# Multi-window pooling encoder layer with expert-choice mixture-of-experts feed-forward

A Trainium2 kernel in raw Bass, and a series of changes to it. Each change is traced through the code, then its result is given.

The kernel runs in raw engine blocks ordered only by semaphores. It first walks 19 overlapping 128-row token tiles through normalisation, banded pooling and router projection, storing `h_acc` and `u_rows`. The vector and tensor engines then search, two bits a trip over `PAIRS` = 15 trips, for each expert's affinity threshold, and `find_slots` turns prefix sums in `bank` into slot numbers. For each of 16 experts, `pick` builds one-hot columns in `picks`, `make_list` multiplies them with `vals` to list the 258 chosen tokens, GpSimd gathers their rows, and the tensor engine applies gate, up and down weights split into high and low parts. Tensors of the early phases are closed before the expert tensors are allocated, so the two groups share SBUF bytes, and semaphore counts keep the old readers ahead of the new writers.

## The inputs

The reference program's inputs, by name, type and shape:

~~~text
x: float32 [1, 2048, 1024]
meta_tokens: float32 [16, 1024]
norm_mix: float32 [1, 1024]
norm_ffn: float32 [1, 1024]
norm_final: float32 [1024]
pool_w: float32 [1, 4, 256, 256]
pool_scale: float32 [1, 1024]
lru_w_in: float32 [0, 1024, 2048]
lru_conv_w: float32 [0, 4, 1024]
lru_conv_b: float32 [0, 1024]
lru_w_gates: float32 [0, 2, 2, 4, 256, 256]
lru_b_gates: float32 [0, 2, 2, 4, 256]
lru_lambda: float32 [0, 2, 1024]
lru_w_out: float32 [0, 1024, 1024]
router_w: float32 [1, 1024, 16]
moe_w_gate: float32 [1, 16, 1024, 2048]
moe_w_up: float32 [1, 16, 1024, 2048]
moe_w_down: float32 [1, 16, 2048, 1024]
~~~

## The kernel

This version passes the check below. Parts that the changes do not touch are left out, as marked.

~~~python
from contextlib import ExitStack
import numpy as np
import concourse.bass as bass
from concourse import mybir
D = 1024
SEQ = 2048
META = 16
T = SEQ + META
NE = 16
CAP = 2 * T // NE
F = 2048
WINDOWS = (2, 4, 8, 16)
G = len(WINDOWS)
GD = D // G
EPS = 1e-6
P = 128
KD = D // P
KF = F // P
HALO = 8
STEP = P - 2 * HALO
NT = -(-(T - 2 * HALO) // STEP)
LAST = T - P
NC24 = 24
NEG_SLOT = -1000.0
SLOT0 = CAP // 2
NBITS = 30
PAIRS = NBITS // 2
TOK_BLOCKS = ((0, 128), (128, 128), (256, CAP - 256))
def tile_start(c):
    return min(STEP * c, LAST)
def tile_valid(c):
    lo = 0 if c == 0 else (HALO if c < NT - 1 else tile_start(NT - 2) + P - HALO - LAST)
    hi = P if c == NT - 1 else P - HALO
    return lo, hi
def constant_columns():
    cols = {}
    at = 0
    for name, n in (("pool", 3 * G * P), ("ident", P), ("tri", P), ("same_expert", P), ("first", NE),
                    ("slots", CAP), ("reset", NE * NT), ("valid", NT), ("valid_m1", NT),
                    ("tok_hi", NT), ("tok_lo", NT), ("worth", 3 * PAIRS), ("offsets", 4 * (PAIRS + 1))):
        cols[name] = (at, at + n)
        at += n
    return cols, at
def constants():
    cols, n = constant_columns()
    a = np.zeros((P, n), np.float32)
    def put(name, v):
        a[:, cols[name][0]:cols[name][1]] = np.asarray(v, np.float32).reshape(P, -1)
# ... lines 49 to 76 left out
    put("tok_lo", tok % 16)
    low = 4.0 ** np.arange(PAIRS - 1, -1, -1)
    put("worth", np.broadcast_to(low[:, None] * [1, 3, 1], (P, PAIRS, 3)))
    put("offsets", np.broadcast_to(np.append(low, 0)[:, None] * [0, 1, 2, 3], (P, PAIRS + 1, 4)))
    return a
def encoder_kernel(nc: bass.Bass, x, meta_tokens, norm_mix, norm_ffn, norm_final, pool_w, pool_scale,
                   router_w, moe_w_gate, moe_w_up, moe_w_down, consts, out):
    f32, f32r = mybir.dt.float32, mybir.dt.float32r
    bf16, i32 = mybir.dt.bfloat16, mybir.dt.int32
    ALU = mybir.AluOpType
    ACT = mybir.ActivationFunctionType
    AX = mybir.AxisListType
    ds = bass.ds
    cols, NCONST = constant_columns()
    POOL_COLS = cols["pool"][1]
    h_acc = nc.dram_tensor("h_acc", [T, D], f32, kind="Internal").ap()
    u_rows = nc.dram_tensor("u_rows", [T, D], f32, kind="Internal").ap()
# ... lines 94 to 97 left out
    ctx = ExitStack()
    with ctx:
        def sb(name, shape, dt, where=ctx):
            return where.enter_context(nc.sbuf_tensor(name, shape, dt))
        def sem(name):
            return ctx.enter_context(nc.semaphore(name))
        raw = sb("raw", [P, 4, 8 * 256], f32)
        w_hi = sb("w_hi", [P, 4, 8, P], f32r)
        w_lo = sb("w_lo", [P, 4, 8, P], f32r)
        ident = sb("ident", [P, P], f32)
        nfin = sb("nfin", [P, D], f32)
        iota = sb("iota", [P, CAP], bf16)
        slot = sb("slot", [P, NE + 1, 20], f32)
        vals = sb("vals", [P, NE + 1, 20, 5], bf16)
        listed = sb("listed", [P, 3, 5], f32)
        picked = sb("picked", [P, 2, NE, NT], bf16)
        tile_cum = sb("tile_cum", [P, 2, NE, NT], f32)
        need = sb("need", [P, NE], f32)
        rank = sb("rank", [P, 2, NE, NT], f32)
        chosen = sb("chosen", [P, NE, NT], f32)
        place = sb("place", [P, NE, NT], f32)
        reset = sb("reset", [P, NE * NT], f32)
        eps = sb("eps", [P, 1], f32)
        carrier = sb("carrier", [P, 2], f32)
        phase12 = ExitStack()
        cst = sb("cst", [P, NCONST], f32, phase12)
        ones = sb("ones", [P, P], f32, phase12)
        ones_b = sb("ones_b", [P, P], bf16, phase12)
        tri_b = sb("tri_b", [P, P], bf16, phase12)
        phase1 = ExitStack()
        pw = sb("pw", [P, KD, GD], f32, phase1)
        pw_hi = sb("pw_hi", [P, KD, GD], f32r, phase1)
        pw_lo = sb("pw_lo", [P, KD, GD], f32r, phase1)
        nmix = sb("nmix", [P, KD], f32, phase1)
        pscale = sb("pscale", [P, D], f32, phase1)
        nffn = sb("nffn", [P, D], f32, phase1)
        rw = sb("rw", [P, KD, NE], f32, phase1)
# ... lines 135 to 144 left out
        phase1.close()
        phase2 = ExitStack()
        lg = sb("lg", [P, NT, NE], f32, phase2)
        peak = sb("peak", [P, NT], f32, phase2)
        total = sb("total", [P, NT], f32, phase2)
        aff = sb("aff", [P, NC24, NE], f32, phase2)
        aff_t = sb("aff_t", [P, 3 * P], f32, phase2)
        above = sb("above", [P, 3, 3 * P], f32, phase2)
        count = sb("count", [P, 3], f32, phase2)
        offsets = sb("offsets", [P, 4 * (PAIRS + 1)], i32, phase2)
        flips = sb("flips", [P, 3], i32, phase2)
        base = sb("base", [P, 1], i32, phase2)
        cand = sb("cand", [P, 4], i32, phase2)
        thr_diag = sb("thr_diag", [P, NE], f32, phase2)
        thr = sb("thr", [P, NE], f32, phase2)
        rest = sb("rest", [P, NT, NE], f32, phase2)
        phase2.close()
        phase12.close()
        idx = sb("idx", [P, 3], i32)
        gates = sb("gates", [P, 3], f32)
        part = sb("part", [P, 3], f32)
        fin = sb("fin", [P, 4, 3], f32)
        idx_now = sb("idx_now", [P, 3], i32)
        gates_now = sb("gates_now", [P, 3], f32)
        picks = sb("picks", [P, 20, CAP], bf16)
        x_hi = sb("x_hi", [P, KD, CAP], f32r)
        x_lo = sb("x_lo", [P, KD, CAP], f32r)
        hid_hi = sb("hid_hi", [P, KF, CAP], f32r)
        hid_lo = sb("hid_lo", [P, KF, CAP], f32r)
        silu = sb("silu", [P, 4, CAP], f32)
        hid = sb("hid", [P, 2, CAP], f32)
# ... lines 176 to 178 left out
        bank = ctx.enter_context(nc.psum_tensor("bank", [P, 8, 512], f32))
        def const(name):
            a, b = cols[name]
            return cst[:, a:b]
        def quarter_view(s, half):
            return raw[:, s, :].rearrange("p (k f) -> p k f", k=8)[:, :, half * P:(half + 1) * P]
        def two_banks(b):
            return bank[:, b:b + 2, :].rearrange("p a b -> p (a b)")
        loaded_pool = sem("loaded_pool")
        loaded_pw = sem("loaded_pw")
        loaded_c = sem("loaded_c")
        loaded_h = [sem(f"loaded_h{s}") for s in range(4)]
        stored_h = [sem(f"stored_h{s}") for s in range(2)]
# ... lines 192 to 218 left out
        aff_t_done = sem("aff_t_done")
        counted = sem("counted")
        summed = sem("summed")
        thr_ready = sem("thr_ready")
        thr_spread = sem("thr_spread")
        picked_done = sem("picked_done")
        vals_done = sem("vals_done")
        prefixed = sem("prefixed")
        split_hi = sem("split_hi")
        split_lo = sem("split_lo")
        picks_done = sem("picks_done")
        listed_ps = sem("listed_ps")
        list_v = sem("list_v")
# ... lines 232 to 238 left out
        silu_done = sem("silu_done")
        hid_done = sem("hid_done")
        hid_hi_done = sem("hid_hi_done")
        hid_lo_done = sem("hid_lo_done")
        y_t_done = sem("y_t_done")
        y_turned = sem("y_turned")
        y_rows_done = sem("y_rows_done")
        scattered = sem("scattered")
        fin_squared = sem("fin_squared")
        fin_rooted = sem("fin_rooted")
        fin_inverted = sem("fin_inverted")
        fin_scaled = sem("fin_scaled")
        fin_loaded = [sem(f"fin_loaded{s}") for s in range(4)]
        fin_stored = [sem(f"fin_stored{s}") for s in range(4)]
        block = ctx.enter_context(nc.Block())
        SMALL = 6
        QE = 48
        NFIN = SEQ // P
        FIRST, TURNS, BODY = 3, 3, 4
        def upto(i0, j, a):
            return i0 + a + 1 + BODY * j
        def turn(i0, j, a, ring):
            return (i0 + a) // ring + 1 + (BODY // ring) * j
        @block.sync
        def _(sp):
            def load_tile(t, s, rows=None):
                src = x2[ds(STEP * t - META, P), :] if rows is None else rows
                sp.dma_start(h_in[:, s, :], src).then_inc(loaded_h[s], 16)
            sp.dma_start(h_in[0:META, 0, :], meta_tokens).then_inc(loaded_h[0], 16)
            sp.dma_start(h_in[META:P, 0, :], x2[0:P - META, :]).then_inc(loaded_h[0], 16)
            sp.dma_start(cst[:, 0:POOL_COLS], consts[:, 0:POOL_COLS]).then_inc(loaded_pool, 16)
            sp.dma_start(pw[:], pool_w[0].rearrange("g (k p) d -> p (g k) d", p=P)).then_inc(loaded_pw, 16)
            sp.dma_start(pscale[:], pool_scale[0].partition_broadcast(P)).then_inc(loaded_pw, 16)
            with nc.allow_non_contiguous_dma(reason="a column of 128 channels per chunk"):
                sp.dma_start(nmix[:], norm_mix[0].rearrange("(k p) -> p k", p=P)).then_inc(loaded_pw, 16)
            load_tile(1, 1)
            load_tile(2, 2)
            sp.dma_start(nffn[:], norm_ffn[0].partition_broadcast(P)).then_inc(loaded_c, 16)
            sp.dma_start(rw[:], router_w[0].rearrange("(k p) e -> p k e", p=P)).then_inc(loaded_c, 16)
            sp.dma_start(ident[:], consts[:, cols["ident"][0]:cols["ident"][1]]).then_inc(loaded_c, 16)
            load_tile(3, 3)
            sp.dma_start(reset[:], consts[:, cols["reset"][0]:cols["reset"][1]]).then_inc(loaded_c, 16)
            sp.dma_start(cst[:, POOL_COLS:], consts[:, POOL_COLS:]).then_inc(loaded_c, 16)
            sp.dma_start(nfin[:], norm_final.partition_broadcast(P)).then_inc(loaded_c, 16)
            def tile_out(i0, j, load=None):
                if isinstance(j, int):
                    lo, hi = tile_valid(i0)
                    row0 = tile_start(i0)
                else:
                    lo, hi = HALO, P - HALO
                    row0 = STEP * i0 + (BODY * STEP) * j
                s = i0 % 2
                sp.wait_ge(mixed, upto(i0, j, 0))
                sp.dma_start(h_acc[ds(row0 + lo, hi - lo), :], h_mid[lo:hi, s, :]).then_inc(stored_h[s], 16)
                if load is not None:
                    load(i0 + 4 + BODY * j, i0 % 4)
                sp.wait_ge(normed, upto(i0, j, 0))
                sp.dma_start(u_rows[ds(row0 + lo, hi - lo), :], u_out[lo:hi, s, :]).then_inc(stored_u[s], 16)
            def load_last_tile(t, s):
                load_tile(t, s, x2[LAST - META:SEQ, :])
            for i in range(FIRST - 1):
                tile_out(i, 0, load_tile)
            with sp.Fori(0, TURNS) as j:
                for r in range(BODY):
                    tile_out(FIRST - 1 + r, j, load_tile)
            def load_piece(view, e, c, s, down=False):
                src = view[e, :, :, c * 256:(c + 1) * 256] if not down else view
                sp.dma_start(raw[:, s, :].rearrange("p (k f) -> p k f", k=8), src).then_inc(loaded_w[s], 16)
            for n, view in enumerate((gate_v, up_v, gate_v, up_v)):
                load_piece(view, 0, n // 2, n)
            for i in range(FIRST - 1 + BODY * TURNS, NT):
                tile_out(i, 0, load_last_tile if i + 4 == NT - 1 else None)
            def gate_up_pieces(e, col, at):
                for n, view in enumerate((gate_v, up_v, gate_v, up_v)):
                    sp.wait_ge(split_lo, at + 2 * n)
                    src = view[ds(e, 1), :, :, ds(col + 256 * (n // 2), 256)]
                    sp.dma_start(raw[:, n, :].rearrange("p (k f) -> p k f", k=8),
                                 src.rearrange("o p k f -> (o p) k f"))\
                      .then_inc(loaded_w[n], 16)
            def expert_pieces(n):
                with sp.Fori(1, 4) as b:
                    gate_up_pieces(n, 512 * b, QE * n + 8 * b - 6)
                for m in range(8):
                    sp.wait_ge(split_lo, QE * n + 32 + 2 * m - 6)
                    src = down_v[ds(n, 1), :, (m % 2) * 8:(m % 2) * 8 + 8, (m // 2) * 256:(m // 2) * 256 + 256]
                    sp.dma_start(raw[:, m % 4, :].rearrange("p (k f) -> p k f", k=8),
                                 src.rearrange("o p k f -> (o p) k f"))\
                      .then_inc(loaded_w[m % 4], 16)
# ... lines 327 to 335 left out
            def load_final(r, s):
                sp.dma_start(raw[:, s, 0:D], h_acc[ds(512 * r + META + P * s, P), :]).then_inc(fin_loaded[s], 16)
            def store_final(r, s):
                sp.wait_ge(fin_scaled, 4 * r + s + 1)
                sp.dma_start(out[0, ds(512 * r + P * s, P), :], raw[:, s, D:2 * D]).then_inc(fin_stored[s], 16)
# ... lines 341 to 351 left out
        def _(pool):
# ... lines 353 to 358 left out
            nc.gpsimd.memset(listed[:], 0.0).then_inc(setup_p, 1)
            pool.wait_ge(loaded_c, 16 * SMALL)
            nc.gpsimd.tensor_copy(tri_b[:], const("tri")).then_inc(setup_p, 1)
            nc.gpsimd.tensor_copy(iota[:], const("slots")).then_inc(setup_p, 1)
            pool.wait_ge(setup_p, 7)
            for k, name in enumerate(("tok_hi", "tok_lo")):
                nc.gpsimd.tensor_copy(vals[:, 0:NE, 0:NT, k],
                                      const(name).unsqueeze(1).broadcast_to([P, NE, NT])).then_inc(vals_done, 1)
            def carry_wait():
                nc.gpsimd.tensor_tensor(carrier[:, 0:1], carrier[:, 1:2], carrier[:, 1:2], ALU.mult)\
                  .then_inc(carrier_set, 1)
            def gather():
                for b, (_, n) in enumerate(TOK_BLOCKS):
                    pool.indirect_dma_start(x_rows[0:n, b, :], None, u_rows,
                                            bass.IndirectOffsetOnAxis(ap=idx[0:n, b:b + 1], axis=0))\
                        .then_inc(gathered, 16)
# ... lines 375 to 380 left out
            for k in range(3):
                dst = vals[:, 0:NE, 0:NT, 2 + k].rearrange("p e c -> p c e")
                nc.gpsimd.tensor_copy(dst, src).then_inc(vals_done, 1)
                if k < 2:
                    pool.wait_ge(vals_done, 3 + 2 * k)
                    nc.gpsimd.tensor_tensor(rest[:], src, dst, ALU.subtract).then_inc(vals_done, 1)
                    pool.wait_ge(vals_done, 4 + 2 * k)
                    src = rest[:]
            for s in range(2):
# ... lines 390 to 394 left out
            with pool.Fori(0, NE) as n:
# ... lines 396 to 399 left out
                gather()
                pool.wait_ge(y_rows_done, 6 * n + 6)
                pool.wait_ge(list_kept, 2 * n + 2)
                pool.wait_ge(carrier_set, 2 * n + 2)
# ... lines 404 to 410 left out
        def _(act):
            def root(dst, src, done):
                nc.scalar.activation(dst, src, ACT.Sqrt, bias=eps[:, 0:1], scale=1.0 / D).then_inc(done, 1)
            nc.scalar.preload_act_table(ACT.Sqrt)
            act.wait_ge(setup_v, 1)
            def square_in(i0, j, a):
                s = (i0 + a) % 4
                act.wait_ge(loaded_h[s], 16 * turn(i0, j, a, 4) + (16 if s == 0 else 0))
                if upto(i0, 0, a - 4) > 0:
                    act.wait_ge(rooted1, upto(i0, j, a - 4))
                nc.scalar.activation(squares[:], h_in[:, s, :], ACT.Square,
                                     accum_out=ss1[:, s:s + 1]).then_inc(squared1, 1)
                act.wait_ge(squared1, upto(i0, j, a))
                root(rms1[:, s:s + 1], ss1[:, s:s + 1], rooted1)
            def step(i0, j):
                def here(a):
                    return i0 + a in range(NT) or not isinstance(j, int)
# ... lines 428 to 464 left out
            def split_ahead(n, block, q):
                a = q + 3
                piece = a // 2
                act.wait_ge(loaded_w[piece % 4], 16 * (piece // 4 + 1) + 16 * (6 * n + block))
                act.wait_ge(quarters, QE * n + 8 * block + a - 3)
                nc.scalar.activation(w_hi[:, a % 4], quarter_view(piece % 4, a % 2), ACT.Copy)\
                  .then_inc(split_hi, 1)
            def round_x(k, done):
                act.wait_ge(x_turned, done)
                nc.scalar.activation(x_hi[:, k], bank[:, 4 + k % 4, 0:CAP], ACT.Copy).then_inc(x_hi_done, 1)
            for a in range(3):
                act.wait_ge(loaded_w[a // 2], 16)
# ... lines 477 to 479 left out
            with act.Fori(0, NE) as n:
# ... lines 481 to 493 left out
                for q in range(16):
# ... lines 495 to 497 left out
                    if q % 4 >= 2:
                        m = 2 * (q // 4) + q % 2
                        act.wait_ge(quarters, QE * n + 32 + q + 1)
                        act.wait_ge(y_turned, 6 * n)
                        nc.scalar.activation(y_t[:, m], bank[:, m % 4, 0:CAP], ACT.Copy).then_inc(y_t_done, 1)
                for f in range(6):
                    b_, k = f % 3, TOK_BLOCKS[f % 3][1]
# ... lines 505 to 507 left out
                    nc.scalar.activation(y_rows[0:k, b_, (f // 3) * 512:(f // 3) * 512 + 512],
                                         bank[0:k, 4 + f % 4, :], ACT.Copy,
                                         scale=gates_now[0:k, b_:b_ + 1]).then_inc(y_rows_done, 1)
            nc.scalar.preload_act_table(ACT.Sqrt)
            with act.Fori(0, NFIN // 4) as r:
# ... lines 513 to 521 left out
        def _(dve):
            nc.vector.memset(eps[:], EPS).then_inc(setup_v, 1)
            def make_band(i0, j, a):
                s = (i0 + a) % 4
                kind = 1 if not isinstance(j, int) else {0: 0, NT - 1: 2}.get(i0 + a, 1)
                dve.wait_ge(rooted1, upto(i0, j, a))
                nc.vector.reciprocal(inv1[:, s:s + 1], rms1[:, s:s + 1]).then_inc(inverted1, 1)
                dve.wait_ge(inverted1, upto(i0, j, a))
                if upto(i0, 0, a - 2) > 0:
                    dve.wait_ge(pooled, upto(i0, j, a - 2))
                nc.vector.tensor_scalar(band[:, s % 2, :], const("pool")[:, kind * G * P:(kind + 1) * G * P],
                                        inv1[:, s:s + 1], None, ALU.mult).then_inc(banded, 1)
            def step(i0, j):
                def here(a):
                    return i0 + a in range(NT) or not isinstance(j, int)
# ... lines 537 to 574 left out
            for i in range(-1, FIRST):
                if i == 1:
                    dve.wait_ge(loaded_c, 16 * SMALL)
                step(i, 0)
            with dve.Fori(0, TURNS) as j:
# ... lines 580 to 584 left out
            def link(ins):
                chain[0] += 1
                ins.then_inc(route_v, 1)
                dve.wait_ge(route_v, chain[0])
            def over_experts(ap):
                return ap.unsqueeze(2).broadcast_to([P, NT, NE])
            def by_expert(ap):
                return ap.rearrange("p c e -> p e c")
# ... lines 593 to 604 left out
            link(nc.vector.tensor_tensor(lg[:], lg[:], over_experts(total[:]), ALU.mult))
            nc.vector.tensor_tensor(aff[:, 0:NT, :], lg[:], over_experts(const("valid_m1")), ALU.add)\
              .then_inc(aff_turned, 1)
            dve.wait_ge(aff_t_done, 1)
            link(nc.vector.tensor_copy(aff_t[:], bank[:, 7, 0:3 * P]))
            with dve.Fori(0, PAIRS) as b:
                dve.wait_ge(route_v, 2 * b + chain[0])
                for k in range(3):
                    nc.vector.tensor_scalar(above[:, k], aff_t[:], cand[:, k + 1:k + 2].bitcast(f32), None,
                                            ALU.is_ge, ALU.add, accum_out=count[:, k:k + 1]).then_inc(counted, 1)
                dve.wait_ge(summed, b + 1)
                nc.vector.scalar_tensor_tensor(out=flips[:], in0=bank[:, 5, 0:3], scalar=CAP - 0.5,
                                               in1=const("worth")[:, ds(3 * b, 3)], op0=ALU.is_ge,
                                               op1=ALU.mult).then_inc(thr_ready, 1)
                dve.wait_ge(thr_ready, b + 1)
                nc.vector.scalar_tensor_tensor(out=base[:], in0=cand[:, 0:1], scalar=flips[:, 0:1],
                                               in1=flips[:, 1:2], op0=ALU.bitwise_xor,
                                               op1=ALU.bitwise_xor).then_inc(route_v, 1)
                dve.wait_ge(route_v, 2 * b + chain[0] + 1)
                nc.vector.scalar_tensor_tensor(out=cand[:], in0=offsets[:, ds(4 * b + 4, 4)],
                                               scalar=base[:, 0:1], in1=flips[:, 2:3].broadcast_to([P, 4]),
                                               op0=ALU.bitwise_xor, op1=ALU.bitwise_xor).then_inc(route_v, 1)
            chain[0] += 2 * PAIRS
            dve.wait_ge(route_v, chain[0])
            nc.vector.tensor_scalar(thr_diag[:], const("first"), cand[:, 0:1].bitcast(f32), None, ALU.mult)\
              .then_inc(thr_ready, 1)
            dve.wait_ge(thr_spread, 1)
            link(nc.vector.tensor_copy(thr[:], bank[:, 5, 0:NE]))
            thr_b = thr[:].unsqueeze(2).broadcast_to([P, NE, NT])
            nc.vector.tensor_tensor(picked[:, 0], by_expert(aff[:, 0:NT, :]), thr_b, ALU.is_gt)\
              .then_inc(picked_done, 1)
            nc.vector.tensor_tensor(picked[:, 1], by_expert(aff[:, 0:NT, :]), thr_b, ALU.is_equal)\
              .then_inc(picked_done, 1)
            def find_slots(e0, e1):
                n = (e1 - e0) * NT
                span = slice(e0 * NT, e1 * NT)
                es = slice(e0, e1)
                for k in range(2):
                    link(nc.vector.tensor_tensor_scan(tile_cum[:, k, es].rearrange("p e c -> p (e c)"),
                                                      reset[:, 0:n], bank[:, 2 + k, span], 0.0,
                                                      ALU.mult, ALU.add))
                for k in range(2):
                    link(nc.vector.tensor_tensor(rank[:, k, es].rearrange("p e c -> p (e c)"), bank[:, k, span],
                                                 tile_cum[:, k, es].rearrange("p e c -> p (e c)"), ALU.add))
                link(nc.vector.tensor_scalar(need[:, es], tile_cum[:, 0, es, NT - 1], -1.0, float(CAP),
                                             ALU.mult, ALU.add))
                need_b = need[:, es].unsqueeze(2).broadcast_to([P, e1 - e0, NT])
                link(nc.vector.tensor_tensor(chosen[:, es], rank[:, 1, es], need_b, ALU.is_lt))
                link(nc.vector.tensor_tensor(chosen[:, es], chosen[:, es], picked[:, 1, es], ALU.mult))
                link(nc.vector.tensor_tensor(chosen[:, es], chosen[:, es], picked[:, 0, es], ALU.add))
                link(nc.vector.tensor_tensor(place[:, es], rank[:, 1, es], need_b, ALU.min))
                link(nc.vector.tensor_tensor(place[:, es], place[:, es], rank[:, 0, es], ALU.add))
                link(nc.vector.scalar_tensor_tensor(out=place[:, es], in0=place[:, es], scalar=-NEG_SLOT - SLOT0,
                                                    in1=chosen[:, es], op0=ALU.add, op1=ALU.mult))
                link(nc.vector.tensor_scalar(slot[:, es, 0:NT], place[:, es], NEG_SLOT, None, ALU.add))
            dve.wait_ge(prefixed, 4)
            find_slots(0, 1)
            def pick(e, c0):
                for c in range(5):
                    src = slot[:, ds(e, 1), ds(c0 + c, 1)].rearrange("p a b -> p (a b)")
                    nc.vector.tensor_scalar(picks[:, ds(c0 + c, 1), :], iota[:].unsqueeze(1), src, None,
                                            ALU.is_equal).then_inc(picks_done, 1)
            def read_list(m):
                dve.wait_ge(listed_ps, m + 1)
                nc.vector.tensor_copy(listed[:, 0:2], bank[:, 6, 0:10].rearrange("p (b v) -> p b v", v=5))\
                  .then_inc(list_v, 1)
                nc.vector.tensor_copy(listed[0:2, 2], bank[0:2, 6, 10:15]).then_inc(list_v, 1)
                dve.wait_ge(list_v, 5 * m + 2)
                nc.vector.tensor_tensor(part[:], listed[:, :, 4], listed[:, :, 3], ALU.add).then_inc(list_v, 1)
                dve.wait_ge(gathered, 48 * m)
                nc.vector.scalar_tensor_tensor(out=idx[:], in0=listed[:, :, 0], scalar=16.0,
                                               in1=listed[:, :, 1], op0=ALU.mult, op1=ALU.add)\
                  .then_inc(list_v, 1)
                dve.wait_ge(list_v, 5 * m + 4)
                nc.vector.tensor_tensor(gates[:], part[:], listed[:, :, 2], ALU.add).then_inc(list_v, 1)
            def split_rest(q, a):
                dve.wait_ge(split_hi, q + 1)
                nc.vector.tensor_tensor(w_lo[:, a % 4], quarter_view(a // 2 % 4, a % 2),
                                        w_hi[:, a % 4].bitcast(f32), ALU.subtract).then_inc(split_lo, 1)
            def rest_of_x(k, count_):
                dve.wait_ge(x_hi_done, count_)
                nc.vector.tensor_tensor(x_lo[:, k], bank[:, 4 + k % 4, 0:CAP], x_hi[:, k].bitcast(f32),
                                        ALU.subtract).then_inc(x_lo_done, 1)
            dve.wait_ge(vals_done, 7)
            for c0 in (0, 5, 10, 15):
                pick(0, c0)
            read_list(0)
            find_slots(1, NE)
            for k in range(KD):
                rest_of_x(k, k + 1)
            with dve.Fori(0, NE) as n:
                with dve.Fori(0, 4) as b:
                    for q in range(8):
                        fc = 2 * (q // 4) + q % 2
                        if q % 4 >= 2:
                            dve.wait_ge(quarters, QE * n + 8 * b + q + 1)
                            dve.wait_ge(silu_done, KF * n + 4 * b + fc + 1)
                            nc.vector.tensor_tensor(hid[:, fc % 2], silu[:, fc], bank[:, q % 4, 0:CAP],
                                                    ALU.mult).then_inc(hid_done, 1)
                        split_rest(QE * n + 8 * b + q + 3, q + 3)
                        if q % 4 >= 2:
                            dve.wait_ge(hid_hi_done, KF * n + 4 * b + fc + 1)
                            col = ds(4 * b + fc, 1)
# ... lines 708 to 713 left out
                for q in range(16):
                    split_rest(QE * n + 32 + q + 3, q + 3)
                    if q == 0:
                        dve.wait_ge(scattered, 48 * n)
                        dve.wait_ge(y_rows_done, 6 * n)
                        dve.wait_ge(list_v, 5 * n + 5)
                        nc.vector.tensor_copy(idx_now[:], idx[:]).then_inc(list_kept, 1)
                        nc.vector.tensor_copy(gates_now[:], gates[:]).then_inc(list_kept, 1)
                        read_list(n + 1)
                    if q >= 8:
                        rest_of_x(q - 8, 8 * n + 8 + q - 7)
            with dve.Fori(0, NFIN // 4) as r:
                for s in range(4):
                    dve.wait_ge(fin_rooted, 4 * r + s + 1)
# ... lines 728 to 735 left out
        def _(pe):
            def mm(dst, lhs, rhs, start, stop):
                return nc.tensor.matmul(dst, lhs, rhs, start=start, stop=stop)
            def turn_block(dst, src):
                n = src.shape[0]
                return nc.tensor.matmul(dst, src, ident[0:n, 0:n], is_transpose=True, start=True, stop=True)
            def step(i0, j):
                def here(a):
                    return i0 + a in range(NT) or not isinstance(j, int)
# ... lines 745 to 760 left out
                if here(0):
# ... lines 762 to 767 left out
                    for g in range(G):
                        dst = bank[:, 2 + g // 2, (g % 2) * GD:(g % 2 + 1) * GD]
                        terms = [(p, w, k) for k in (2 * g, 2 * g + 1)
                                 for p, w in ((pooled_hi, pw_hi), (pooled_hi, pw_lo), (pooled_lo, pw_hi))]
                        for n, (p, w, k) in enumerate(terms):
                            last = mm(dst, p[:, s, k * P:(k + 1) * P], w[:, k, :], n == 0, n == len(terms) - 1)
                    last.then_inc(projected, 1)
                if here(-2):
# ... lines 776 to 779 left out
                    for k in range(KD):
                        last = turn_block(bank[:, 4 + k // 4, (k % 4) * P:(k % 4 + 1) * P],
                                          u_out[:, s, k * P:(k + 1) * P])
                    last.then_inc(turned, 1)
            for i in range(-1, FIRST):
                if i == 2:
                    pe.wait_ge(loaded_c, 16 * SMALL)
                step(i, 0)
            with pe.Fori(0, TURNS) as j:
                for r in range(BODY):
                    step(FIRST + r, j)
            for i in range(FIRST + BODY * TURNS, NT + 3):
                step(i, 0)
            pe.wait_ge(setup_p, 7)
            pe.wait_ge(aff_turned, 1)
            for b in range(3):
                last = turn_block(bank[:, 7, b * P:(b + 1) * P],
                                  aff[:, 8 * b:8 * b + 8, :].rearrange("p c e -> p (c e)"))
            last.then_inc(aff_t_done, 1)
            with pe.Fori(0, PAIRS) as b:
                pe.wait_ge(counted, 3 * b + 3)
                mm(bank[:, 5, 0:3], const("same_expert"), count[:], True, True).then_inc(summed, 1)
            pe.wait_ge(thr_ready, PAIRS + 1)
            mm(bank[:, 5, 0:NE], ones[:], thr_diag[:], True, True).then_inc(thr_spread, 1)
            for k in range(2):
                pe.wait_ge(picked_done, k + 1)
                src = picked[:, k].rearrange("p e c -> p (e c)")
                mm(bank[:, k, 0:NT * NE], tri_b[:], src, True, True).then_inc(prefixed, 1)
                mm(bank[:, 2 + k, 0:NT * NE], ones_b[:], src, True, True).then_inc(prefixed, 1)
            def make_list(e, m):
                first = isinstance(m, int)
                if not first:
                    pe.wait_ge(picks_done, 20 * m + 20)
                    pe.wait_ge(y_rows_done, 6 * m - 6)
                for b, (s0, n) in enumerate(TOK_BLOCKS):
                    for c in range(NT):
                        if first and b == 0 and c % 5 == 0:
                            pe.wait_ge(picks_done, c + 5)
                        v = vals[:, ds(e, 1), c, :].rearrange("p a v -> p (a v)")
                        last = mm(bank[0:n, 6, 5 * b:5 * b + 5], picks[:, c, s0:s0 + n], v, c == 0, c == NT - 1)
                last.then_inc(listed_ps, 1)
            def turn_x(k, m):
                if k < 4:
                    if k == 2:
                        pe.wait_ge(list_v, 5 * m + 2)
                else:
                    pe.wait_ge(x_lo_done, 8 * m + k - 3)
                for b, (s0, n) in enumerate(TOK_BLOCKS):
                    last = turn_block(bank[:, 4 + k % 4, s0:s0 + n], x_rows[0:n, b, k * P:(k + 1) * P])
                last.then_inc(x_turned, 1)
            def products(dst, slot4, rhs_hi, rhs_lo, start, stop):
                for k in range(8):
                    mm(dst, w_hi[:, slot4, k], rhs_hi[:, k], start and k == 0, False)
                    mm(dst, w_hi[:, slot4, k], rhs_lo[:, k], False, False)
                    last = mm(dst, w_lo[:, slot4, k], rhs_hi[:, k], False, stop and k == 7)
                return last
            pe.wait_ge(vals_done, 7)
            make_list(0, 0)
            pe.wait_ge(gathered, 48)
            for k in range(KD):
                turn_x(k, 0)
            with pe.Fori(0, NE) as n:
                with pe.Fori(0, 4) as b:
                    done = KF * n + 4 * b
                    for q in range(8):
                        fc = 2 * (q // 4) + q % 2
                        pe.wait_ge(split_lo, QE * n + 8 * b + q + 1)
                        dst = bank[:, q % 4, 0:CAP]
                        if q == 0:
                            pe.wait_ge(x_lo_done, 8 * n + 8)
                        pe.wait_ge(silu_done if q % 4 < 2 else hid_done, done + max(fc - 1, 0))
                        if q < 4:
                            pe.wait_ge(y_t_done, 8 * n)
                        last = products(dst, q % 4, x_hi, x_lo, True, True)
                        last.then_inc(quarters, 1)
                make_list(n + 1, n + 1)
                for q in range(16):
                    m = 2 * (q // 4) + q % 2
                    first_half = q % 4 < 2
                    pe.wait_ge(split_lo, QE * n + 32 + q + 1)
                    pe.wait_ge(hid_lo_done, KF * n + (8 if q < 2 else KF))
                    if first_half:
                        if m < 4:
                            pe.wait_ge(silu_done if m < 2 else hid_done, KF * n + KF)
                        else:
                            pe.wait_ge(y_t_done, 8 * n + m - 3)
                    half = slice(0, 8) if first_half else slice(8, 16)
                    last = products(bank[:, m % 4, 0:CAP], q % 4, hid_hi[:, half], hid_lo[:, half],
                                    first_half, not first_half)
                    last.then_inc(quarters, 1)
                    if q == 7:
# ... lines 871 to 875 left out
                for f in range(6):
# ... lines 877 to 881 left out
                    else:
                        pe.wait_ge(y_rows_done, 6 * n + f - 3)
                    for m in range(4):
                        last = turn_block(bank[0:k, 4 + f % 4, m * P:(m + 1) * P],
                                          y_t[:, 4 * half + m, s0:s0 + k])
                    last.then_inc(y_turned, 1)
_INS = ["x", "meta_tokens", "norm_mix", "norm_ffn", "norm_final", "pool_w", "pool_scale", "router_w",
        "moe_w_gate", "moe_w_up", "moe_w_down"]
def kernel(**inputs):
# ... lines 891 to 894 left out
    for name in _INS:
        a = np.ascontiguousarray(inputs[name])
        arrays[f"in_{name}"] = a
        args.append(nc.dram_tensor(f"in_{name}", a.shape, mybir.dt.from_np(a.dtype), kind="ExternalInput").ap())
    table = constants()
    arrays["in_consts"] = table
    args.append(nc.dram_tensor("in_consts", table.shape, mybir.dt.float32, kind="ExternalInput").ap())
    args.append(nc.dram_tensor("out_0", (1, SEQ, D), mybir.dt.float32, kind="ExternalOutput").ap())
# ... lines 903 to 906 left out
~~~

## The check

Each version is built for the chip and then run in the instruction-level simulator with its race detector on. The run must end, and the outputs must be finite and agree with the reference within bounds. A version can fail by a data race (a PSUM bank conflict among them), a semaphore race, a deadlock, NaN or inf, wrong values, a read of memory that it has not written, or a refusal by the build. The simulator fills memory that was never written with NaN and refuses most reads of bytes that still belong to an earlier tile.

## Change 1, to the kernel above

~~~diff
--- before.py
+++ after.py
@@ -803,18 +803,14 @@
             mm(bank[:, 5, 0:NE], ones[:], thr_diag[:], True, True).then_inc(thr_spread, 1)
             for k in range(2):
                 pe.wait_ge(picked_done, k + 1)
-                src = picked[:, k].rearrange("p e c -> p (e c)")
+                src = picked[:, k].rearrange("p c e -> p (c e)")
                 mm(bank[:, k, 0:NT * NE], tri_b[:], src, True, True).then_inc(prefixed, 1)
                 mm(bank[:, 2 + k, 0:NT * NE], ones_b[:], src, True, True).then_inc(prefixed, 1)
             def make_list(e, m):
-                first = isinstance(m, int)
-                if not first:
-                    pe.wait_ge(picks_done, 20 * m + 20)
-                    pe.wait_ge(y_rows_done, 6 * m - 6)
+                pe.wait_ge(picks_done, 20 * m + 20)
+                pe.wait_ge(y_rows_done, 6 * m if isinstance(m, int) else 6 * m - 6)
                 for b, (s0, n) in enumerate(TOK_BLOCKS):
                     for c in range(NT):
-                        if first and b == 0 and c % 5 == 0:
-                            pe.wait_ge(picks_done, c + 5)
                         v = vals[:, ds(e, 1), c, :].rearrange("p a v -> p (a v)")
                         last = mm(bank[0:n, 6, 5 * b:5 * b + 5], picks[:, c, s0:s0 + n], v, c == 0, c == NT - 1)
                 last.then_inc(listed_ps, 1)
@@ -833,7 +829,6 @@
                     mm(dst, w_hi[:, slot4, k], rhs_lo[:, k], False, False)
                     last = mm(dst, w_lo[:, slot4, k], rhs_hi[:, k], False, stop and k == 7)
                 return last
-            pe.wait_ge(vals_done, 7)
             make_list(0, 0)
             pe.wait_ge(gathered, 48)
             for k in range(KD):
~~~

The change relabels the axes in the `picked` rearrange, makes `make_list` wait once for all twenty `picks_done` increments plus a `y_rows_done` count, and drops the tensor engine's `vals_done` wait. Two things are to be checked: whether every write of `vals` is ordered before `make_list(0, 0)` reads it, and whether `src` still flattens `picked` in the expert-major order that `find_slots` slices by `span`.

GpSimd increments `vals_done` seven times: two `tok_hi`/`tok_lo` copies, then three copies and two `rest` subtractions in `for k in range(3)`. On the vector queue `dve.wait_ge(vals_done, 7)` stands ahead of the four `pick(0, c0)` calls, which give 5 increments of `picks_done` each, 20 in all. `make_list(0, 0)` now waits for `20 * m + 20`, which is 20, so its first matmul runs only after all seven `vals_done` increments and all twenty columns. Its `y_rows_done` wait is for 0 and blocks nothing, and no `pick(0, c0)` needs the list, so no circle forms. For m = n + 1 the counts are still 20m + 20 and 6m - 6.

`picked` is `[P, 2, NE, NT]`, so `picked[:, k]` has 16 experts and then 19 tiles. A rearrange binds its names by position: in `"p c e -> p (c e)"` the letter c is the expert axis and e the tile axis. Expert x, tile t lands in column 19x + t of 304, exactly what `span = slice(e0 * NT, e1 * NT)` cuts. The matmuls see the same operand.

Verdict: it passes the check.

Result: the version passed the check.

## Change 2, to the kernel above

~~~diff
--- before.py
+++ after.py
@@ -251,7 +251,7 @@
         fin_loaded = [sem(f"fin_loaded{s}") for s in range(4)]
         fin_stored = [sem(f"fin_stored{s}") for s in range(4)]
         block = ctx.enter_context(nc.Block())
-        SMALL = 6
+        SMALL = 5
         QE = 48
         NFIN = SEQ // P
         FIRST, TURNS, BODY = 3, 3, 4
@@ -277,7 +277,6 @@
             sp.dma_start(rw[:], router_w[0].rearrange("(k p) e -> p k e", p=P)).then_inc(loaded_c, 16)
             sp.dma_start(ident[:], consts[:, cols["ident"][0]:cols["ident"][1]]).then_inc(loaded_c, 16)
             load_tile(3, 3)
-            sp.dma_start(reset[:], consts[:, cols["reset"][0]:cols["reset"][1]]).then_inc(loaded_c, 16)
             sp.dma_start(cst[:, POOL_COLS:], consts[:, POOL_COLS:]).then_inc(loaded_c, 16)
             sp.dma_start(nfin[:], norm_final.partition_broadcast(P)).then_inc(loaded_c, 16)
             def tile_out(i0, j, load=None):
~~~

The change deletes the DMA that loads `reset` from `consts` and lowers `SMALL` from 6 to 5, leaving the rest as it was. Two things are to be checked: whether every element of `reset` that `tensor_tensor_scan` reads in `find_slots` has been written, and whether `16 * SMALL` equals the full count of the DMAs that still increment `loaded_c`.

`reset = sb("reset", [P, NE * NT], f32)` reserves 16 * 19 = 304 columns in `ctx`. The deleted `sp.dma_start(reset[:], ...)` is the line that filled them, and the diff puts no other write in its place. The table's `reset` columns still arrive on chip through `cst[:, POOL_COLS:]`, but that is a different tensor. After `dve.wait_ge(prefixed, 4)` the vector engine calls `find_slots(0, 1)`. There n is 19, and the first `tensor_tensor_scan` takes `reset[:, 0:n]` as the factor that restarts the running sum at each expert. Those 19 columns hold nothing that was written.

The loads that still increment `loaded_c` are `nffn`, `rw`, `ident`, `cst[:, POOL_COLS:]` and `nfin`. Five times 16 is 80, and `16 * SMALL` is 80, so each wait on `loaded_c` can be met and means that all five have landed. That count is right, but none of the five fills `reset`. The scan of expert 0 therefore reads unwritten SBUF, which the check refuses; a chip would multiply by leftover bytes.

Verdict: it reads memory that it has not written, or goes out of bounds.

Result: the version read memory that it had not written, or went out of bounds.

~~~text
RuntimeError: Attempt to read data for sbuf tensor reset (id: 21) accessed memory that's uninitialized
~~~

## Change 3, on top of change 1

~~~diff
--- before.py
+++ after.py
@@ -110,13 +110,6 @@
         slot = sb("slot", [P, NE + 1, 20], f32)
         vals = sb("vals", [P, NE + 1, 20, 5], bf16)
         listed = sb("listed", [P, 3, 5], f32)
-        picked = sb("picked", [P, 2, NE, NT], bf16)
-        tile_cum = sb("tile_cum", [P, 2, NE, NT], f32)
-        need = sb("need", [P, NE], f32)
-        rank = sb("rank", [P, 2, NE, NT], f32)
-        chosen = sb("chosen", [P, NE, NT], f32)
-        place = sb("place", [P, NE, NT], f32)
-        reset = sb("reset", [P, NE * NT], f32)
         eps = sb("eps", [P, 1], f32)
         carrier = sb("carrier", [P, 2], f32)
         phase12 = ExitStack()
@@ -157,6 +150,12 @@
         cand = sb("cand", [P, 4], i32, phase2)
         thr_diag = sb("thr_diag", [P, NE], f32, phase2)
         thr = sb("thr", [P, NE], f32, phase2)
+        picked = sb("picked", [P, 2, NE, NT], bf16, phase2)
+        tile_cum = sb("tile_cum", [P, 2, NE, NT], f32, phase2)
+        need = sb("need", [P, NE], f32, phase2)
+        rank = sb("rank", [P, 2, NE, NT], f32, phase2)
+        chosen = sb("chosen", [P, NE, NT], f32, phase2)
+        place = sb("place", [P, NE, NT], f32, phase2)
         rest = sb("rest", [P, NT, NE], f32, phase2)
         phase2.close()
         phase12.close()
@@ -251,7 +250,7 @@
         fin_loaded = [sem(f"fin_loaded{s}") for s in range(4)]
         fin_stored = [sem(f"fin_stored{s}") for s in range(4)]
         block = ctx.enter_context(nc.Block())
-        SMALL = 6
+        SMALL = 5
         QE = 48
         NFIN = SEQ // P
         FIRST, TURNS, BODY = 3, 3, 4
@@ -277,7 +276,6 @@
             sp.dma_start(rw[:], router_w[0].rearrange("(k p) e -> p k e", p=P)).then_inc(loaded_c, 16)
             sp.dma_start(ident[:], consts[:, cols["ident"][0]:cols["ident"][1]]).then_inc(loaded_c, 16)
             load_tile(3, 3)
-            sp.dma_start(reset[:], consts[:, cols["reset"][0]:cols["reset"][1]]).then_inc(loaded_c, 16)
             sp.dma_start(cst[:, POOL_COLS:], consts[:, POOL_COLS:]).then_inc(loaded_c, 16)
             sp.dma_start(nfin[:], norm_final.partition_broadcast(P)).then_inc(loaded_c, 16)
             def tile_out(i0, j, load=None):
@@ -641,7 +639,7 @@
                 es = slice(e0, e1)
                 for k in range(2):
                     link(nc.vector.tensor_tensor_scan(tile_cum[:, k, es].rearrange("p e c -> p (e c)"),
-                                                      reset[:, 0:n], bank[:, 2 + k, span], 0.0,
+                                                      const("reset")[:, 0:n], bank[:, 2 + k, span], 0.0,
                                                       ALU.mult, ALU.add))
                 for k in range(2):
                     link(nc.vector.tensor_tensor(rank[:, k, es].rearrange("p e c -> p (e c)"), bank[:, k, span],
@@ -803,14 +801,15 @@
             mm(bank[:, 5, 0:NE], ones[:], thr_diag[:], True, True).then_inc(thr_spread, 1)
             for k in range(2):
                 pe.wait_ge(picked_done, k + 1)
-                src = picked[:, k].rearrange("p c e -> p (c e)")
+                src = picked[:, k].rearrange("p e c -> p (e c)")
                 mm(bank[:, k, 0:NT * NE], tri_b[:], src, True, True).then_inc(prefixed, 1)
                 mm(bank[:, 2 + k, 0:NT * NE], ones_b[:], src, True, True).then_inc(prefixed, 1)
             def make_list(e, m):
-                pe.wait_ge(picks_done, 20 * m + 20)
                 pe.wait_ge(y_rows_done, 6 * m if isinstance(m, int) else 6 * m - 6)
                 for b, (s0, n) in enumerate(TOK_BLOCKS):
                     for c in range(NT):
+                        if b == 0 and c % 5 == 0:
+                            pe.wait_ge(picks_done, 20 * m + c + 5)
                         v = vals[:, ds(e, 1), c, :].rearrange("p a v -> p (a v)")
                         last = mm(bank[0:n, 6, 5 * b:5 * b + 5], picks[:, c, s0:s0 + n], v, c == 0, c == NT - 1)
                 last.then_inc(listed_ps, 1)
@@ -829,6 +828,7 @@
                     mm(dst, w_hi[:, slot4, k], rhs_lo[:, k], False, False)
                     last = mm(dst, w_lo[:, slot4, k], rhs_hi[:, k], False, stop and k == 7)
                 return last
+            pe.wait_ge(vals_done, 7)
             make_list(0, 0)
             pe.wait_ge(gathered, 48)
             for k in range(KD):
~~~

The change moves `picked`, `tile_cum`, `need`, `rank`, `chosen` and `place` into `phase2`, replaces the `reset` buffer and its load by `const("reset")`, and splits the `picks_done` wait. Two things are to be checked: whether the moved buffers keep their bytes from later-allocated tensors until `find_slots(1, NE)` ends, and whether the `reset` columns of `cst` are still intact when that call scans them.

`cst` has 2683 fp32 columns, 10732 bytes per partition, and heads `phase12`; the moved buffers sit roughly 21 to 30 KB past its start. After `phase2.close()` and `phase12.close()` the freed bytes go, in order, to six small tensors (108 bytes before padding), `picks` (10320), `x_hi` (8256), `x_lo` (8256) and `hid_hi` (16512). The moved buffers thus lie under `x_lo` and `hid_hi`. `rest_of_x` writes `x_lo` behind `find_slots(1, NE)` on the vector queue, whose steps each end in a `link` wait. `hid_hi` belongs to the expert loop, whose first products wait for `x_lo_done`. This place holds.

Ahead of `reset` in `cst` stand 1536 + 3 * 128 + 16 + 258 = 2194 columns, so it occupies bytes 8776 to 9992. One `picks` column is 516 bytes, and `pick(0, 15)` writes columns 15 to 19, about bytes 7848 to 10428 of the same region. `find_slots(0, 1)` scans before that. `find_slots(1, NE)` scans `const("reset")[:, 0:n]` with n = 285 after it, and finds bytes that now belong to `picks`.

Verdict: it reads memory that it has not written, or goes out of bounds.

Result: the version read memory that it had not written, or went out of bounds.

~~~text
RuntimeError: Attempt to read data for sbuf tensor cst (id: 17) accessed memory that's potentially conflicting with
  - picks (line 101, 
~~~
